# A change to a kernel

A Trainium2 kernel in Tile. Each change is traced through the code before it is run; then its result is given, and at the end why.

## The inputs

From the reference program:

~~~python
D_MODEL = 1024
BATCH = 1
SEQ = 1024
DEPTH = 2
PLE_DIM = 256
N_EVEN = (DEPTH + 1) // 2
N_ODD = DEPTH // 2
A_WIDTH = D_MODEL // 2
A_GROUPS = 4
A_GROUP_DIM = A_WIDTH // A_GROUPS
A_CHUNK = 128
B_HEADS = 4
B_HEAD_DIM = (D_MODEL // 2) // B_HEADS
B_WIDTH = B_HEADS * B_HEAD_DIM
B_CONV = 4
B_CHUNK = 64
C_HEADS = 8
C_HEAD_DIM = D_MODEL // (2 * C_HEADS)
C_VALUE_DIM = 2 * C_HEAD_DIM
Q_BLOCK = 128
D_FF = 4 * D_MODEL
EVEN_IN = 2 * A_WIDTH + 4 * B_WIDTH + 2 * B_HEADS
NORM_EPS = 1e-6
RES_SCALE = 0.5
kernel_name = 'hybrid_gmlp_gdn_diffattn_trunk'
_drawn_inputs = setup_inputs
def setup_inputs(seed: int = 0) -> dict:
    key = jax.random.key(seed)
    ks = jax.random.split(key, 32)
    f32 = jnp.float32
    def normal(k, shape, scale):
        return jax.random.normal(k, shape, f32) * scale
    def gain(k, shape):
        return 1.0 + 0.1 * jax.random.normal(k, shape, f32)
    dt = jnp.exp(jax.random.uniform(ks[9], (N_EVEN, B_HEADS), f32,
                                    minval=math.log(1e-3), maxval=math.log(1e-1)))
    return {
        'x': normal(ks[0], (BATCH, SEQ, D_MODEL), 1.0),
        'p': normal(ks[1], (DEPTH, BATCH, SEQ, PLE_DIM), 1.0),
        'ln_mix_e': gain(ks[2], (N_EVEN, D_MODEL)),
        'w_in_e': normal(ks[3], (N_EVEN, D_MODEL, EVEN_IN), D_MODEL ** -0.5),
        'gmlp_v_gain': gain(ks[4], (N_EVEN, A_WIDTH)),
        'gmlp_ws': normal(ks[5], (N_EVEN, A_GROUPS, A_CHUNK, A_CHUNK), A_CHUNK ** -0.5),
        'gmlp_bs': gain(ks[6], (N_EVEN, A_GROUPS, A_CHUNK)),
        'gdn_conv': normal(ks[7], (N_EVEN, B_CONV, 3 * B_WIDTH), B_CONV ** -0.5),
        'gdn_a_log': jnp.log(jax.random.uniform(ks[8], (N_EVEN, B_HEADS), f32, minval=1.0, maxval=16.0)),
        'gdn_dt_bias': dt + jnp.log(-jnp.expm1(-dt)),
        'gdn_out_gain': gain(ks[10], (N_EVEN, B_HEAD_DIM)),
        'w_out_e': normal(ks[11], (N_EVEN, A_WIDTH + B_WIDTH, D_MODEL), (A_WIDTH + B_WIDTH) ** -0.5 * RES_SCALE),
        'ln_mix_o': gain(ks[12], (N_ODD, D_MODEL)),
        'w_qkv_o': normal(ks[13], (N_ODD, D_MODEL, 3 * C_HEADS * C_VALUE_DIM), D_MODEL ** -0.5),
        'attn_q_gain': gain(ks[14], (N_ODD, C_HEAD_DIM)),
        'attn_k_gain': gain(ks[15], (N_ODD, C_HEAD_DIM)),
        'diff_lambda': normal(ks[16], (N_ODD, 4, C_HEAD_DIM), 0.1),
        'attn_sub_gain': gain(ks[17], (N_ODD, C_VALUE_DIM)),
        'w_out_o': normal(ks[18], (N_ODD, C_HEADS * C_VALUE_DIM, D_MODEL), (C_HEADS * C_VALUE_DIM) ** -0.5 * RES_SCALE),
        'ln_mlp': gain(ks[19], (DEPTH, D_MODEL)),
        'w_mlp1': normal(ks[20], (DEPTH, D_MODEL, D_FF), D_MODEL ** -0.5),
        'w_mlp2': normal(ks[21], (DEPTH, D_FF, D_MODEL), D_FF ** -0.5 * RES_SCALE),
        'ln_ple': gain(ks[22], (DEPTH, D_MODEL)),
        'w_ple_gate': normal(ks[23], (DEPTH, D_MODEL, D_MODEL), D_MODEL ** -0.5),
        'w_ple_proj': normal(ks[24], (DEPTH, PLE_DIM, D_MODEL), PLE_DIM ** -0.5 * RES_SCALE),
    }
def setup_inputs(seed=0):
    import zlib
    import numpy as np
    out = dict(_drawn_inputs(seed))
    spreads = {}
    factors = {'gmlp_v_gain': 3.496,
     'attn_q_gain': 3.067,
     'attn_k_gain': 3.262,
     'ln_ple': 5.002,
     'diff_lambda': 3.143}
    for name, (base, spread) in spreads.items():
        noise = np.random.default_rng([zlib.crc32(name.encode()), seed]).standard_normal(out[name].shape)
        drawn = base * np.exp(spread * noise) if base else spread * noise
        out[name] = __import__('jax').numpy.asarray(drawn.astype(out[name].dtype))
    for name, factor in factors.items():
        out[name] = (out[name] * factor).astype(out[name].dtype)
    return out
~~~

## The kernel

This version passes the check below. Parts that the changes do not touch are left out, as marked.

~~~python
import contextlib
import functools
import itertools
import math
from contextlib import ExitStack
import concourse.bass as bass
import concourse.tile as tile
from concourse import mybir
from concourse.masks import make_identity
F32 = mybir.dt.float32
F32R = mybir.dt.float32r
AF = mybir.ActivationFunctionType
# ... lines 13 to 16 left out
P = 128
D = 1024
S = 1024
KT = D // P
NT = S // P
# ... lines 22 to 25 left out
AHEAD = 7
WB = 12
EARLY = 3000
LAG = 3
# ... lines 30 to 40 stand in the diff
class Ordered:
    def __init__(self, tc):
        self.tc, self.engine = tc, tc.nc.tensor
        self.fill = False
        self.start(0)
    def start(self, lag):
        self.lag, self.last, self.before = lag, None, [None] * lag
        self.floor = None
    def slot(self):
        self.before.append(self.last)
# ... lines 51 to 66 left out
class Weight:
    def __init__(self, T, srcs, nk, m, lo_engine=None, per=2, raws=None):
        self.T, self.srcs, self.nk, self.m, self.per, self.raws = T, srcs, nk, m, per, raws or []
        self.lo_engine = lo_engine or T.nc.vector
        self.tiles = []
        self.pieces = -(-nk // per)
    def split(self, upto=None):
        while len(self.tiles) < min(upto or self.pieces, self.pieces):
            if len(self.raws) == len(self.tiles):
                self.load()
            self.tiles.append(self.T.parts(self.raws[len(self.tiles)], self.lo_engine))
    def load(self):
        ks = slice(len(self.raws) * self.per, min(self.nk, (len(self.raws) + 1) * self.per))
        raw = self.T.raw(ks.stop - ks.start, self.m)
        for ap, c in self.srcs:
            self.T.nc.sync.dma_start(raw[:, :, c : c + ap.shape[1]], ap.rearrange("(k p) m -> p k m", p=P)[:, ks])
        self.raws.append(raw)
    def at(self, k, cols=slice(None)):
        return [x[:, k % self.per, cols] for x in self.tiles[k // self.per]]
class Proj:
    def __init__(self, label, srcs, m, units, n, lo_engine=None):
        self.label, self.srcs, self.m, self.units, self.n, self.lo_engine = label, srcs, m, units, n, lo_engine
class Trunk:
    def __init__(self, tc, ctx):
        self.tc, self.nc = tc, tc.nc
        nc = self.nc
        self.cp = ctx.enter_context(tc.tile_pool(name="const", bufs=1))
        self.wp = ctx.enter_context(tc.tile_pool(name="w", bufs=2))
        self.hp = ctx.enter_context(tc.tile_pool(name="hs", bufs=1))
        ctx.enter_context(tc.tile_pool(name="gap", bufs=1)).tile([P, 8], F32, name="gap")
        self.tp = ctx.enter_context(tc.tile_pool(name="tmp", bufs=TB))
        self.sp = ctx.enter_context(tc.tile_pool(name="small", bufs=2))
# ... lines 99 to 101 left out
        self.dp = ctx.enter_context(tc.tile_pool(name="dram", bufs=1, space=DRAM))
# ... lines 103 to 114 left out
    def nm(self, s):
        self.n += 1
        return f"{s}_{self.n}"
    def tmp(self, cols=HT):
        t = self.tp.tile([P, HT], F32, tag="t", name=self.nm("t"))
        return t if cols == HT else t[:, :cols]
    def slot(self, tag, shape, dt=F32, name="s"):
        return self.rp.tile(shape, dt, tag=tag, name=self.nm(name))
    def aux(self, shape, tag, name):
        return self.ps.tile(shape, F32, tag=tag, name=self.nm(name))
    def mm_ps(self):
        self.turn += 1
        return self.aux([P, HT], self.wide[self.turn % len(self.wide)], "mm")
    def aux_ps(self):
        return self.aux([P, HT], "aux", "aux")
    def raw(self, n, m):
        return self.wp.tile([P, n, m], F32, tag="raw", name=self.nm("raw"), bufs=RB)
    def parts(self, raw, lo_engine):
        hi, lo = (self.wp.tile(list(raw.shape), F32R, tag="w", name=self.nm("w"), bufs=WB) for _ in range(2))
# ... lines 134 to 140 left out
    def stream(self, projs, first=None):
# ... lines 142 to 160 left out
    def mm3(self, ps, a, b, first, last, more=False):
# ... lines 162 to 171 left out
    def split(self, src, hi, lo, lo_engine=None):
        inst = self.nc.scalar.copy(hi, src)
        mark = self.casts.pop(0) if self.casts else None
        if mark:
            self.pe.behind(inst, mark)
        inst = (lo_engine or self.nc.vector).tensor_tensor(lo, src, f32(hi), ALU.subtract)
        if self.first_lo:
            self.pe.behind(inst, self.first_lo)
            self.first_lo = None
        self.split_mark = inst.ins.name
        return hi, lo
# ... lines 183 to 223 left out
    def mlp(self, x, x_tags, gain, w1, w2, gain_next, h_dram, p, last):
# ... lines 225 to 298 left out
        def sums(c):
            s1 = self.slot("B", [P, 2, 2, 256], F32, "s1")
            s1 = [s1[:, i] for i in range(2)]
# ... lines 302 to 335 left out
        def rest(c):
            u, g11 = us.pop(c), g11s.pop(c)
            g12, g21, g22, v, g2 = work()
            s1, s2, s3, a22 = sums(c)
# ... lines 340 to 368 left out
        def chained(c):
            u, g11, x = us.pop(c), g11s.pop(c), xs.pop(c)
            g12, g21, g22, v, g2 = work()
            s1, s2, s3, a22 = sums(c)
# ... lines 373 to 404 left out
        t3, t2, make_t4, make_t1 = operands()
# ... lines 406 to 422 left out
        keep = {}
# ... lines 424 to 429 left out
        def left(n, kt):
# ... lines 431 to 435 left out
            if n == 5:
                s1 = keep[1, kt] = load2(kept(0, kt), 1, 0, kt)
# ... lines 438 to 440 left out
            if n == 3:
                s4 = load2(raw(), 0, 1, kt)
                tt(s4, s4, keep[0, kt], ALU.add)
                return tt(s4, s4, keep[1, kt], ALU.subtract)
            if n == 7:
                s3 = load2(raw(), 1, 0, kt)
# ... lines 447 to 464 left out
        def add(m0, h, ps, done=lambda m, h: None):
# ... lines 466 to 568 left out
    def ple_out(self, pT, acc, gain, wg, wpj, out):
# ... lines 570 to 574 left out
        R = range(4)
# ... lines 576 to 597 left out
        def weight_p(l):
            ws = []
# ... lines 600 to 615 left out
        def projected(i, q, wp, cols=slice(0, HT)):
# ... lines 617 to 627 left out
        def gate(i, q, ps, plus, cols=slice(0, HT)):
# ... lines 629 to 634 left out
        def put(i, l, q, y, pp, pt, cols=slice(0, HT)):
# ... lines 636 to 645 left out
        u.append(self.sp.tile([P, HT], F32, tag="sqs0", name=self.nm("u"), bufs=1))
# ... lines 647 to 650 left out
        u.append(self.sp.tile([P, HT], F32, tag="sqs1", name=self.nm("u"), bufs=1))
        nc.scalar.copy(u[3], pss[3])
        t2 = [self.slot(f"c{8 + k}", [P, HT], F32, "t2") for k in R]
# ... lines 654 to 664 left out
        s1, s2 = ([self.hp.tile([P, HT], F32, tag=f"{n}1{k}", name=self.nm("s")) for k in R] for n in ("hi", "lo"))
# ... lines 666 to 673 left out
        for q in R:
            ps = product(q, a22, t4s)
            w.append(self.slot(f"c{8 + q}", [P, HT], F32, "w"))
            nc.scalar.copy(w[q], ps)
# ... lines 678 to 680 left out
        def make_s3(k):
            z = self.tmp()
            nc.scalar.activation(z, acc[k][1], AF.Copy, scale=gain[:, k : k + 1])
# ... lines 684 to 689 left out
        s1s = left(0, 0, lambda k: s1[k])
# ... lines 691 to 699 left out
        s4s = left(0, 4, lambda k: scaled(s2[k], 4 + k, 0, s2[k], ALU.add))
# ... lines 701 to 703 left out
        for q in R:
            pss.append(product(q, s1s, t1s))
# ... lines 706 to 710 left out
        halves = slice(0, 256), slice(256, HT)
        ys = [gate(0, 3, pss[3], u[3], cols) for cols in halves]
        self.pe.floor = self.pe.mark
        pt = transposed(0, 1, 3)
        for y, cols in zip(ys, halves):
            put(0, 1, 3, y, projected(0, 3, wp, cols), pt, cols)
        self.pe.floor = None
    def idle(self, n):
        for _ in range(n):
            self.pe.matmul(self.unread, lhsT=self.ident, rhs=self.ident, start=True, stop=True)
    def load_x(self, rows, half, gain, h_dram):
# ... lines 722 to 724 left out
        def keep(k, ps):
            xt = self.slot(f"c{k % 4}", [P, HT], F32, "xt")
            (nc.vector.tensor_copy if k % 4 else nc.scalar.copy)(xt, ps)
            nc.sync.dma_start(h_dram[k, :, half * HT : (half + 1) * HT], xt)
# ... lines 729 to 733 left out
        late, his = [], []
        def turn(k, ps, ts):
            for t in ts:
                self.pe.transpose(ps[:, t * P : (t + 1) * P], rows[t][:, k * P : (k + 1) * P], self.ident)
        def bank(k):
            return self.aux([P, HT], "aux" if half else BANKS[k % 4], "aux")
        early = []
        if not half:
            early = [bank(0), bank(1)]
            for ts, n in ((range(2), WAIT[0]), (range(2, 4), WAIT[1])):
                for k in range(2):
                    turn(k, early[k], ts)
# ... lines 746 to 748 left out
        for k in range(KT):
            if early:
                ps = early.pop(0)
            else:
                if not half and k > 3:
                    keep(*late.pop(0))
# ... lines 755 to 757 left out
            self.put_h(k, half, ps, gain[:, k : k + 1])
            his.append(self.hi_mark)
            if not half and k in (1, 3, 5):
                self.casts.append(self.hi_mark)
            late.append((k, ps))
            if half:
                keep(*late.pop())
# ... lines 765 to 770 stand in the diff
            ms = self.sp.tile([P, 4], F32, tag="ms", name=self.nm("ms"))
            nc.vector.tensor_tensor(ms, ss[:, 0], ss[:, 1], ALU.add)
            nc.vector.tensor_scalar(ms, ms, 1.0 / D, EPS, ALU.mult, ALU.add)
            self.take_hs(half, ms)
        while late:
            keep(*late.pop(0))
# ... lines 777 to 801 left out
    def attention(self, w_qkv, w_out, gain_next, h_dram):
# ... lines 803 to 816 left out
        def tok(t):
            return t // 4, slice((t % 4) * P, (t % 4 + 1) * P)
        def proj(label, srcs, t2s, evac):
            def units(w):
                for t2 in t2s:
                    ps = self.mm_ps()
                    for i in range(2):
                        h, c = tok(2 * t2 + i)
                        for k in range(KT):
                            self.mm3(ps[:, 256 * i : 256 * (i + 1)], [x[:, c] for x in hs[h][k]], w.at(k), k == 0, k == KT - 1)
                            if k == 3 or (k == 7 and i == 0):
                                yield None
                    yield evac(t2, ps)
            n = 256 // len(srcs)
            return Proj(label, [(ap, i * n) for i, ap in enumerate(srcs)], 256, units, 4 * len(t2s), nc.gpsimd)
        def proj_qk(hd, qk):
            def evac(t2, ps):
                if not qk:
                    qk.append([self.slot(f"c{2 * (hd % 2) + i}", [P, 4, P], F32, "q") for i in range(2)])
                    qk.append([self.slot(f"c{4 + i}", [P, 4, P], F32, "k") for i in range(2)])
# ... lines 837 to 851 left out
        def proj_v(pr, hf, out):
            def evac(t2, ps):
                if len(out) == pr:
                    out.append(self.slot(f"A{pr % 2}", [P, NT, 256], F32, "v"))
# ... lines 856 to 859 left out
        half = (slice(0, 64), slice(64, P))
        qlow = [self.slot(t, [P, 2, 2 * P], F32R, "ql") for t in ("c13", "d0")]
# ... lines 862 to 895 left out
        class Block:
# ... lines 897 to 906 left out
            def logits(me, r):
# ... lines 908 to 917 left out
                for c in range(nch):
                    k0, k1 = c * HT, min(n, (c + 1) * HT)
# ... lines 920 to 932 left out
            def transpose(me):
                me.aT = []
                for c in range((me.n + HT - 1) // HT):
                    k0, k1 = 4 * c, min(me.b + 1, 4 * c + 4)
# ... lines 937 to 941 left out
            def value(me):
# ... lines 943 to 955 left out
                bs = slice(4 * hf, 4 * hf + 4)
# ... lines 957 to 996 left out
        for _ in range(24):
# ... lines 998 to 1001 left out
        def pump():
            i = state[0] = state[0] + 1
            for (i0, u0), (i1, u1) in zip(marks, marks[1:]):
                if i0 < i <= i1:
                    want = u0 + (u1 - u0) * (i - i0) / (i1 - i0)
                    while state[1] < want:
                        next(fill)
                        state[1] += 1
            if i > TAIL:
                next(tail, None)
        def tails():
            puts = put_halves()
            for hf in range(2):
# ... lines 1015 to 1019 left out
                yield from self.mix_part(hf, KA[hf], w_out, h_dram)
            yield from puts
        tail = tails()
        blocks = []
        for g in range(8 * NB + 2):
            if g < 8 * NB:
                hd, b = divmod(g, NB)
                blocks.append(Block(hd, b))
# ... lines 1028 to 1030 left out
            pump()
# ... lines 1032 to 1035 left out
            pump()
# ... lines 1037 to 1040 left out
            pump()
            if g > 1:
                blocks[g - 2].value()
            pump()
# ... lines 1045 to 1049 left out
        for _ in tail:
            pass
        put_o(7, 0, os[7][0])
        put_o(7, 1, os[7][1])
    def mix_part(self, h, n, w_out, h_dram):
        nc = self.nc
        cols = slice(h * HT, (h + 1) * HT)
        for m in range(KT):
            if m % 2 == 0:
                w = self.weight(w_out[0 : n * P, m * P : (m + 2) * P], n, 256)
            res = self.tmp()
            nc.sync.dma_start(res, h_dram[m, :, cols])
            ps = self.mm_ps()
            for k in range(n):
                self.mm3(ps, w.at(k, slice((m % 2) * P, (m % 2 + 1) * P)), self.mixed[h][k], k == 0, k == n - 1)
# ... lines 1065 to 1067 left out
            nc.sync.dma_start(h_dram[m, :, cols], res)
    def mix_out(self, h, acc, w_out, h_dram, gain_next, k0=0, late=0):
        nc = self.nc
        cols = slice(h * HT, (h + 1) * HT)
        n = KT - k0
# ... lines 1073 to 1075 left out
        if late:
            order[: 2 * n] = sorted(order[: 2 * n], key=lambda o: (o[1] >= n - late, o))
        for m, i in order:
            ml = m % (wide // P)
            if i == 0:
                if ml == 0:
                    w = self.weight(w_out[k0 * P :, m * P : m * P + wide], n, wide, per=512 // wide)
                a = place[m] = acc(m)
                nc.sync.dma_start(a, h_dram[m, :, cols])
                pss[m] = self.mm_ps()
            a, ps = place[m], pss[m]
            k = (i + late) % n
            if h == 1 and k0 and (m, i) == (5, 0):
                self.pe.floor = self.rb_mark
            self.mm3(ps, w.at(k, slice(ml * P, (ml + 1) * P)), self.mixed[h][k0 + k], i == 0, i == n - 1)
# ... lines 1091 to 1096 left out
            nc.sync.dma_start(h_dram[m, :, cols], a)
            yield
        self.sqs_last = self.sqs[h]
        if h == 0:
# ... lines 1101 to 1103 left out
            for m in range(KT):
                a = acc(m)
                inst = nc.vector.scalar_tensor_tensor(a, a, gain_next[:, m : m + 1], self.rb[0], ALU.mult, ALU.mult)
# ... lines 1107 to 1109 left out
                nc.scalar.copy(hi, a)
                lows.append(nc.vector.tensor_tensor(lo, a, f32(hi), ALU.subtract).ins.name)
        yield
# ... lines 1113 to 1119 stand in the diff
        HD = 128
        mk = self.cp.tile([P, 192], F32, name="mk")
        eye, nm1, lm = mk[:, 0:32], mk[:, 32:64], mk[:, 64:192].rearrange("p (l j) -> p l j", j=32)
        carved = [self.slot(f"c{12 + i}", [P, 512], F32, "carved") for i in range(2)]
        used = [0, 0]
        def carve(shape, i=1):
# ... lines 1126 to 1128 left out
            assert used[i] <= 512
# ... lines 1130 to 1140 left out
        aux = self.aux
# ... lines 1142 to 1167 left out
        def gates():
# ... lines 1169 to 1179 left out
            pg = aux([P, 3, NC * G], "aux", "pg")
# ... lines 1181 to 1186 left out
            nc.scalar.copy(hi, pg[:, 0])
            for k in range(2):
                nc.scalar.copy(parts[:, k, 0], f32(hi))
                nc.vector.tensor_tensor(parts[:, k, 1], pg[:, 0], f32(hi), ALU.subtract)
            pt = aux([P, P], "aux", "pgt")
            self.pe.transpose(pt, parts.rearrange("p k q x -> p (k q x)"), self.ident)
            nc.scalar.copy(own[64:P], pt[64:P])
# ... lines 1194 to 1197 left out
        def spatial_weights():
            wsr = self.tmp().rearrange("p (g t) -> p g t", g=G)
            nc.sync.dma_start(wsr, ws.rearrange("g t s -> t g s"))
            pt = aux([P, G, P], "aux", "pws")
# ... lines 1202 to 1206 left out
        def proj_qkv(i, j, hfs):
            def units(w):
                for hf in hfs:
                    if (i, hf) not in qkv:
                        qkv[i, hf] = self.slot(f"A{i + 3 * hf}", [P, G, HT], F32, "qkv")
# ... lines 1212 to 1220 stand in the diff
                        for k in range(0 if first else KT):
                            self.mm3(ps, w.at(k, slice(ml * P, (ml + 1) * P)), hs[hf][k], k == 0, k == KT - 1)
                            if k < KT - 1:
                                yield None
                        cx = self.slot(f"c{10 + m % 2}", [P, 3 + HT], F32, "cx")
                        if hf:
                            nc.vector.tensor_copy(cx[:, 0:3], tails[:, m])
                        else:
                            nc.vector.memset(cx[:, 0:3], 0.0)
                        nc.vector.tensor_tensor(cx[:, 3:], ps, rb[hf], ALU.mult)
                        if not hf:
                            nc.vector.tensor_copy(tails[:, m], cx[:, HT : HT + 3])
                        y = self.tmp()
                        nc.scalar.activation(y, cx[:, 3:], AF.Copy, scale=conv[:, 3, m : m + 1])
                        for tap in range(3):
                            nc.vector.scalar_tensor_tensor(y, cx[:, tap : tap + HT], conv[:, tap, m : m + 1], y, ALU.mult, ALU.add)
                        th = self.tmp()
                        nc.scalar.activation(th, y, AF.Tanh, scale=0.5)
                        nc.vector.scalar_tensor_tensor(qkv[i, hf][:, m % 4], th, 1.0, y, ALU.add, ALU.mult)
                        made.add((i, hf, m % 4))
                        yield None
            c0 = 1024 + i * 512 + j * 256
            return Proj("qkv", [(w_in[:, c0 : c0 + 256], 0)], 256, units, 16 * len(hfs), qkv_lo)
        def proj_tok(label, w, t2, done):
            wide = w.m > 256
            ps = [] if wide else [self.mm_ps()]
            for i in range(2):
                t = 2 * t2 + i
                c = slice((t % 4) * P, (t % 4 + 1) * P)
                if wide:
                    ps.append(self.mm_ps())
# ... lines 1252 to 1256 left out
            yield done(ps if wide else [ps[0][:, 0:256], ps[0][:, 256:512]])
        def proj_z(j):
            def units(w):
                for t2 in range(4):
                    def done(ps):
                        z = self.tmp() if j else self.slot(f"c{2 + t2 % 2}", [P, HT], F32, "z")
                        for i in range(2):
                            if j == 0:
                                nc.vector.tensor_scalar(ba[:, 2 * t2 + i], ps[i][:, 256:264], rt(2 * t2 + i), None, ALU.mult)
                            nc.scalar.activation(z[:, i * 256 : (i + 1) * 256], ps[i][:, 0:256], AF.Copy, scale=rt(2 * t2 + i))
                        th = self.tmp() if j else self.slot(f"c{4 + t2 % 2}", [P, HT], F32, "z")
                        nc.scalar.activation(th, z, AF.Tanh, scale=0.5)
                        nc.vector.scalar_tensor_tensor(z, th, 1.0, z, ALU.add, ALU.mult)
                        nc.gpsimd.tensor_tensor(z.rearrange("p (a d) -> p a d", d=HD), z.rearrange("p (a d) -> p a d", d=HD), bc(og, 4, 1), ALU.mult)
                        nc.sync.dma_start(z_dram[2 * t2 : 2 * t2 + 2, :, j * 256 : (j + 1) * 256].rearrange("t p f -> p t f"), z.rearrange("p (t f) -> p t f", t=2))
                    yield from proj_tok("z", w, t2, done)
                made.add(f"z{j}")
            srcs = [(w_in[:, 2560 + j * 256 : 2816 + j * 256], 0)] + ([(w_in[:, 3072:3080], 256)] if j == 0 else [])
            return Proj("z", srcs, 264 if j == 0 else 256, units, 32, z_lo)
        uv_dram = self.dp.tile([2, NT, P, 512], F32, name="uv_dram")
        def beside(main, side, every, start=0):
            for n, x in enumerate(main):
                if n >= start and n % every == 0:
                    next(side, None)
                yield x
        def proj_uv(col, j):
            def units(w):
                for t2 in range(4):
                    def done(ps):
                        if (col, j) == (0, 1) and t2 < 2:
                            for i in range(2):
                                nc.scalar.activation(guv[0, 0][:, 2 * t2 + i, 256:512], ps[i], AF.Gelu_apprx_tanh, scale=rt(2 * t2 + i))
                            return
                        t = self.tmp()
                        for i in range(2):
                            nc.scalar.activation(t[:, 256 * i : 256 * (i + 1)], ps[i], AF.Gelu_apprx_tanh, scale=rt(2 * t2 + i))
# ... lines 1293 to 1299 stand in the diff
            c0 = col * 512 + j * 256
# ... lines 1301 to 1313 stand in the diff
                for i in range(2):
                    nc.vector.tensor_reduce(mean[:, i], gv[:, 2 * t2 + i].rearrange("p (g d) -> p g d", d=HD), AX.X, ALU.add)
                nc.vector.tensor_scalar(mean, mean, -1.0 / HD, None, ALU.mult)
                sq = self.tmp(HD)
                for i, g, x in part:
                    nc.scalar.activation(sq, x, AF.Square, bias=mean[:, i, g : g + 1], accum_out=var[:, i, g : g + 1])
                nc.vector.tensor_scalar(var, var, 1.0 / HD, EPS, ALU.mult, ALU.add)
                rv = self.sp.tile([P, 2, G], F32, tag="lrv", name=self.nm("rv"))
                nc.gpsimd.tensor_tensor(flat(rv), flat(var), self.mhalf[:, 0:8], ALU.pow)
                nc.vector.tensor_tensor(mean, mean, rv, ALU.mult)
                for i, g, x in part:
                    nc.scalar.activation(x, x, AF.Identity, scale=rv[:, i, g : g + 1], bias=mean[:, i, g : g + 1])
                for i in range(2):
# ... lines 1327 to 1332 stand in the diff
        def gate(hf, hs):
            gu, gv = guv[0, hf], guv[1, hf]
            for t in range(4):
                ps = aux([P, G, HD], "aux", "pgm")
                for i in hs:
                    self.pe.matmul(ps[:, i], lhsT=wT[:, i], rhs=gv[:, t, i * HD : (i + 1) * HD], start=True, stop=True)
                for i in hs:
                    a = gu[:, t, i * HD : (i + 1) * HD]
                    nc.vector.scalar_tensor_tensor(a, ps[:, i], bs[:, i : i + 1], a, ALU.add, ALU.mult)
                yield
            for i in hs:
                pt = aux([P, 4, P], "aux", "pab")
                for t in range(4):
                    self.pe.transpose(pt[:, t], gu[:, t, i * HD : (i + 1) * HD], self.ident)
# ... lines 1347 to 1354 stand in the diff
            yield from gate(0, (2, 3))
        gating = first_gates()
        def second_gates():
            load_u(1)
            yield
            yield from gate(1, range(G))
        def put_ab(hf, k, pt):
            hi = self.hp.tile([P, HT], F32R, tag=f"hi{hf}{k}", name=self.nm("ahi"))
            lo = self.hp.tile([P, HT], F32R, tag=f"lo{hf}{k}", name=self.nm("alo"))
            nc.scalar.copy(hi, flat(pt))
            nc.vector.tensor_tensor(lo, flat(pt), f32(hi), ALU.subtract)
            self.mixed[hf][k] = (hi, lo)
# ... lines 1367 to 1373 stand in the diff
                yield
        spill = self.dp.tile([NC, 2, P, G * P], F32, name="spill")
        diag = self.dp.tile([2, 2, 2, NC // 2, G, 32, 32], F32, name="diag")
# ... lines 1377 to 1380 left out
        def blocks(d, u, rows, cols, n=slice(None)):
            return d[u, n, rows, cols].rearrange("n i j -> i n j")
        nbe = small["nbe"]
        def part(i, c):
            hf = c // 4
            assert all((i, hf, m) in made for m in range(G))
            return qkv[i, hf][:, :, slice((c % 4) * P, (c % 4 + 1) * P)]
# ... lines 1388 to 1392 left out
        def keep(c, i, t):
            nc.sync.dma_start(spill[c, i], flat(t))
# ... lines 1395 to 1398 left out
        def scale(hf):
            cs = slice(4 * hf, 4 * hf + 4)
            rk = inverse_length(flat(lengths[hf]), "rk", 4).rearrange("p (c h) -> p c h", h=G)
            sc = scales[hf] = self.sp.tile([P, 4, G], F32, tag="sc", name=self.nm("sc"), bufs=2)
            nc.vector.scalar_tensor_tensor(sc, rk, -1.0, rk, ALU.mult, ALU.mult)
            nc.vector.tensor_tensor(sc, sc, beta[:, cs], ALU.mult)
            nc.vector.tensor_tensor(nbe[:, cs], sc, ec[:, cs], ALU.mult)
            nc.vector.tensor_tensor(hb[:, cs], hb[:, cs], rk, ALU.mult)
        def keys(c):
            k = part(1, c)
            pt = aux([P, G, P], "tr", "pk")
# ... lines 1410 to 1418 left out
            keep(c, 1, kt)
            if c % 4 == 3:
                scale(c // 4)
        def decay(c):
            w = sums[:, 1, (c % 4) * P : (c % 4 + 1) * P]
            nc.scalar.activation(w, own, AF.Copy, scale=in_chunk[:, c])
            pd = aux([P, G, P], "aux", "pd")
            self.pe.matmul(flat(pd), lhsT=w, rhs=flat(others), start=True, stop=True)
            for other in (1, -1):
                e = ring[:, c % 4] if other > 0 else self.slot(("c2", "c3", "c6", "d0")[c % 4], [P, G, P], F32, "dec")
                nc.scalar.activation(e, pd, AF.Exp, scale=float(other))
                nc.gpsimd.affine_select(e, e, pattern=[[0, G], [-other, P]], base=0, channel_multiplier=other, compare_op=ALU.is_gt if other > 0 else ALU.is_ge, fill=0.0)
            keep(c, 0, e)
        def system(c):
            am, k, sc = ring[:, c % 4], part(1, c), scales[c // 4][:, c % 4]
            pp = aux([P, G, P], "tr" if c > 3 else "aux", "pkk")
            for h in range(G):
                self.pe.matmul(pp[:, h], lhsT=k[:, h], rhs=k[:, h], start=True, stop=True)
            for h in range(G):
                nc.vector.scalar_tensor_tensor(am[:, h], pp[:, h], sc[:, h : h + 1], am[:, h], ALU.mult, ALU.mult)
            for b in range(4):
                z = slice(32 * b, 32 * b + 32)
                nc.sync.dma_start(diag[c % 2, b % 2, b // 2, c // 2].rearrange("h i j -> i h j"), am[z, :, z])
            nc.sync.dma_start(of_chunk(am_dram, c), am)
        sys, low = {}, (slice(0, 64), slice(64, P))
        quad = [[slice(64 * u + 32 * i, 64 * u + 32 * i + 32) for i in range(2)] for u in range(2)]
        def solve():
# ... lines 1446 to 1450 left out
            for u, p in itertools.product(range(2), range(2)):
                nc.sync.dma_start(ay[p][quad[u][1]], blocks(am_dram, u, slice(64 * p + 32, 64 * p + 64), slice(64 * p, 64 * p + 32)))
            xt = self.slot("A0", [P, 2, 16, 64], F32, "xts")
            nc.gpsimd.memset(xt.rearrange("p a n j -> p (a n j)"), 0.0)
            for u in range(2):
                nc.sync.dma_start(blocks(xt_dram, u, low[1], low[0]), xt[low[u], 0])
            a64 = [self.slot(n, [P, 8, 64], F32, "a64") for n in ("c1", "c6")]
            for i, u in itertools.product(range(2), range(2)):
                nc.sync.dma_start(a64[i][low[u]], blocks(am_dram, u, low[1], low[0], slice(8 * i, 8 * i + 8)))
# ... lines 1460 to 1476 left out
            sys.update(dt=dt, d=a, x=x, xt=xt, ay=ay, a64=a64)
        def merge():
            dt, d, xt, ay, a64 = (sys[n] for n in ("dt", "d", "xt", "ay", "a64"))
            xn = flat(sys["x"]).rearrange("p (n j) -> p n j", j=64)
            halves = [slice(16 * p, 16 * p + 16) for p in range(2)]
# ... lines 1482 to 1487 left out
            py = [aux([P, 16, 32], "tr", "py") for _ in range(2)]
            for p in (1, 0):
                for n, u in itertools.product(range(16), range(2)):
                    z0, z1 = quad[u]
                    product(py[p][z0, n], lhsT=ay[p][z1, n], rhs=dt[z1, 16 * p + n])
                for u in range(2):
                    z0 = quad[u][0]
                    if p:
                        nc.vector.tensor_copy(ay[p][z0], py[p][z0])
                    else:
                        inst = nc.scalar.copy(ay[p][z0], py[p][z0])
                last = self.pe.mark
            for u in range(2):
                nc.gpsimd.memset(xn[quad[u][0], :, 32:64], 0.0)
            for i, u in itertools.product((1, 0), range(2)):
                nc.scalar.copy(xt[quad[u][i], 1, :, 32 * i : 32 * i + 32], dt[quad[u][i], halves[1]])
            for i, u in itertools.product(range(2), range(2)):
                self.pe.behind(nc.scalar.copy(xn[quad[u][i], :, 32 * i : 32 * i + 32], d[quad[u][i], halves[0]]), inst.ins.name)
            for i, u in itertools.product((1, 0), range(2)):
                self.pe.behind(nc.scalar.copy(xt[quad[u][i], 0, :, 32 * i : 32 * i + 32], dt[quad[u][i], halves[0]]), inst.ins.name)
            yield
            for p in range(2):
                pz = aux([P, 16, 32], "aux", "pz")
                for n, u in itertools.product(range(16), range(2)):
                    z0 = quad[u][0]
# ... lines 1513 to 1519 stand in the diff
                    nc.sync.dma_start(blocks(xt_dram, u, low[p], low[p]), xt[low[u], p])
            yield
            yt = self.slot("B", [P, 2, 8, 64], F32, "yt")
            for i in range(2):
                py = aux([P, 8, 64], "tr", "py")
                for n, u in itertools.product(range(8), range(2)):
                    product(py[low[u], n], lhsT=a64[i][low[u], n], rhs=xt[low[u], 1, 8 * i + n])
                (nc.vector.tensor_copy if i else nc.scalar.copy)(yt[:, i], py)
# ... lines 1528 to 1530 left out
            for i in (1, 0):
                pz = aux([P, 8, 64], "aux", "pz")
                for n, u in itertools.product(range(8), range(2)):
                    product(pz[low[u], n], lhsT=xn[low[u], 8 * i + n], rhs=yt[low[u], i, n])
                last = self.pe.mark
                (nc.vector.tensor_copy if i else nc.scalar.copy)(z[:, i], pz)
                for u in range(2):
                    nc.sync.dma_start(blocks(xt_dram, u, low[0], low[1], slice(8 * i, 8 * i + 8)), z[low[u], i])
            yield
        mid = {}
        def prep(c):
# ... lines 1542 to 1544 left out
            xt = self.slot(f"c{4 + c % 2}", [P, G, P], F32, "xt")
            nc.sync.dma_start(xt, of_chunk(xt_dram, c))
            yield
            pt = aux([P, G, P], "tr", "pv")
# ... lines 1549 to 1555 left out
            pt = aux([P, G, P], "tr", "pq")
            for h in range(G):
                self.pe.transpose(pt[:, h], q[:, h], self.ident)
            sq = self.slot(("d0", "c6")[c % 2], [P, G, HD], F32, "sq")
# ... lines 1560 to 1564 left out
            pp = aux([P, G, P], "sc", "pkq")
# ... lines 1566 to 1569 left out
            mid[c] = [xt, k, kt, vb, nbe[:, c], q, qk, rq]
            yield
        def step(c, st):
            xt, k, kt, vb, nbe, q, qk, rq = mid.pop(c)
            pk = aux([P, G, HD], "sc", "pks")
# ... lines 1575 to 1578 left out
            po = aux([P, G, HD], "sc", "po1")
# ... lines 1580 to 1582 left out
            nc.vector.tensor_tensor(o, po, bc(ec[:, c], HD), ALU.mult)
            yield
            pv = aux([P, G, HD], "sc", "pvn")
            for h in range(G):
# ... lines 1587 to 1592 stand in the diff
                for h in range(G):
                    self.pe.matmul(pu[:, h], lhsT=kt[:, h], rhs=vn[:, h], start=True, stop=True)
                st2 = self.slot(f"c{7 + (c + 1) % 2}", [P, G, HD], F32, "state")
                for h in range(G):
                    nc.vector.scalar_tensor_tensor(st2[:, h], st[:, h], etot[:, c, h : h + 1], pu[:, h], ALU.mult, ALU.add)
                states.append(st2)
            po = aux([P, G, HD], "sc", "po2")
# ... lines 1600 to 1602 left out
            outs.append((c, o, vn, rq))
            yield
        def emit_out(c, o, vn, rq):
# ... lines 1606 to 1617 left out
            assert "z1" in made
            nc.sync.dma_start(vn, z_dram[c].rearrange("p (h d) -> p h d", d=HD))
            nc.gpsimd.tensor_tensor(o, o, vn, ALU.mult)
            closed.append(c)
        def mixing():
            t = []
            def acc(m):
                if m % 4 == 0 and len(t) == m // 4:
                    t.append(self.slot(("A1", "A0")[m // 4], [P, 4, HT], F32, "acc"))
# ... lines 1627 to 1629 left out
            yield from beside(self.mix_out(0, acc, w_out, h_dram, gain_next, late=G), side, 4, 16)
            for _ in side:
                yield
            self.x0 = [acc(m) for m in range(KT)]
        states = [state]
        fill = itertools.chain(self.stream([
            proj_qkv(1, 0, (0,)), proj_qkv(2, 0, (0,)), proj_qkv(1, 1, (0, 1)), proj_z(0),
# ... lines 1637 to 1643 stand in the diff
            nonlocal done
            self.pe.fill = True
            while done < n:
                next(fill, None)
                done += 1
                if done % 5 == 0:
# ... lines 1650 to 1657 stand in the diff
        for t, ap in ((dtb, dt_bias), (nea, a_log), (og, o_gain)):
            nc.sync.dma_start(t, ap.partition_broadcast(P))
        nc.vector.tensor_scalar(og, og, 0.5, None, ALU.mult)
        for _ in rest_of_x:
            pass
        pump(96)
# ... lines 1664 to 1668 left out
        pump(108)
        def run(g, slot=True):
            with self.tc.high_priority(EARLY):
                end = next(g, 1)
            if not end and slot:
                self.pe.slot()
        def out():
            with self.tc.high_priority(EARLY):
                while outs:
                    emit_out(*outs.pop(0))
# ... lines 1679 to 1681 left out
        def chunk(st, front, n, parts=SLOTS):
            gens = dict(s=st, p=front)
            for what, units in zip(parts, share(n, len(parts))):
# ... lines 1685 to 1689 left out
                pump(done + units)
# ... lines 1691 to 1694 left out
        for i, n in enumerate(share(FILLA, len(SYSTEMS))):
            with self.tc.high_priority(EARLY):
                for what in SYSTEMS[i].split():
                    dict(k=keys, d=decay, s=system)[what[0]](int(what[1]))
            self.pe.slot()
            pump(done + n)
        for n in share(FILLB, 10):
            next(solver)
# ... lines 1703 to 1708 stand in the diff
        f = prep(0)
        run(f, False)
        chunk(none, f, FILLD, ("", "p", "", ""))
# ... lines 1712 to 1719 left out
        while outs:
            emit_out(*outs.pop(0))
        for _ in fill:
            pass
        for _ in put_b(1):
            pass
def trunk(tc, x, p, ln_mix_e, w_in_e, gmlp_v_gain, gmlp_ws, gmlp_bs, gdn_conv, gdn_a_log, gdn_dt_bias, gdn_out_gain,
          w_out_e, ln_mix_o, w_qkv_o, attn_q_gain, attn_k_gain, diff_lambda, attn_sub_gain, w_out_o, ln_mlp, w_mlp1,
          w_mlp2, ln_ple, w_ple_gate, w_ple_proj, masks, out):
    with ExitStack() as ctx:
        T = Trunk(tc, ctx)
        nc = tc.nc
        h_dram = T.dp.tile([KT, P, S], F32, name="h_dram")
        xs = x[0].rearrange("(h u t p) f -> h u p t f", h=2, u=2, p=P)
        def rows(half):
            tiles = [T.slot(("A1", "A2", "A4", "A5")[2 * half + u], [P, 2, D], F32, "x") for u in range(2)]
            n = 2 * D // HT if half == 0 else 2
            for c in range(n):
                cols = slice(c * D // n, (c + 1) * D // n)
                for u in range(2):
                    queue = nc.scalar if half == 0 and c < 2 and u else nc.sync
                    queue.dma_start(tiles[u][:, :, cols], xs[half, u, :, :, cols])
                if half == 0:
                    first.load()
            return [tiles[t // 2][:, t % 2] for t in range(4)]
        cols = T.cp.tile([P, P], F32, name="cols")
        vr = T.tmp()
        T.unread = T.aux([P, P], "sc", "idle")
        T.idle(IDLE)
        first = Weight(T, [(w_in_e[0][:, 1536:1792], 0)], KT, 256)
        nc.scalar.dma_start(vr[0:8, 0:P], ln_mix_e[0].rearrange("(k p) -> k p", p=P))
        x0 = rows(0)
        pt = T.aux_ps()
        T.pe.transpose(pt[:, 0:8], vr[0:8, 0:P], T.ident[0:8, 0:8])
        T.first_lo = nc.vector.tensor_copy(cols[:, 0:8], pt[:, 0:8]).ins.name
        gain = [cols[:, i : i + 8] for i in (0, 8, 24, 40, 16, 32)]
# ... lines 1756 to 1766 stand in the diff
            nc.sync.dma_start(vr[24:40, 0:P], ln_ple.rearrange("l (k p) -> (l k) p", p=P))
            nc.sync.dma_start(vr[40:48, 0:P], ln_mix_o[0].rearrange("(k p) -> k p", p=P))
            nc.sync.dma_start(vr[48:96, 0:P], gdn_conv[0].rearrange("t (m p) -> (t m) p", p=P))
            nc.sync.dma_start(vr[96:100, 0:P], gmlp_bs[0])
            pt = T.aux_ps()
# ... lines 1772 to 1778 stand in the diff
            accs = [None] * 4
            def acc_of(m, h):
                i = 2 * h + m // 4
                if accs[i] is None:
                    accs[i] = T.slot(f"A{i}", [P, 4, HT], F32, "acc")
                return accs[i][:, m % 4]
            if layer:
                T.new_hs()
                for _ in T.mix_out(0, lambda m: acc_of(m, 0), w_out_o[0], h_dram, gain[4], KA[0]):
                    pass
            for _ in T.mix_out(1, lambda m: acc_of(m, 1), (w_out_e, w_out_o)[layer][0], h_dram, gain[3 * layer + 1], KA[1] * layer):
                pass
            x = [[acc_of(m, 0) for m in range(KT)] if layer else T.x0, [acc_of(m, 1) for m in range(KT)]]
            T.wide = ("mm", "tr", "aux", "sc")
            acc, pT = T.mlp(x, (("A0", "A1") if layer else ("A1", "A0"), ("A2", "A3")), gain[3 * layer + 1], w_mlp1[layer], w_mlp2[layer], gain[3 * layer + 2], h_dram, p[layer, 0], layer == 1)
            T.wide = ("mm", "sc" if layer else "tr")
            if layer:
                T.ple_out(pT, acc, gain[5], w_ple_gate[1], w_ple_proj[1], out[0])
                break
            T.ple(pT, acc, w_ple_gate[0], w_ple_proj[0], gain[3], h_dram)
            T.wide = ("mm",)
            T.attention(w_qkv_o[0], w_out_o[0], gain[4], h_dram)
_INS = ['x', 'p', 'ln_mix_e', 'w_in_e', 'gmlp_v_gain', 'gmlp_ws', 'gmlp_bs', 'gdn_conv', 'gdn_a_log', 'gdn_dt_bias',
        'gdn_out_gain', 'w_out_e', 'ln_mix_o', 'w_qkv_o', 'attn_q_gain', 'attn_k_gain', 'diff_lambda', 'attn_sub_gain',
# ... lines 1803 to 1812 left out
def kernel(**inputs):
# ... lines 1814 to 1816 left out
    from concourse import mybir as _mybir
    from concourse.bass_utils import run_bass_kernel_spmd as _run
    nc = _bacc.Bacc("TRN2", target_bir_lowering=False, num_devices=1)
    arrays, args = {}, []
    for name in _INS + ['masks']:
        a = _np.ascontiguousarray(inputs[name]) if name != 'masks' else _masks()
        arrays[f"in_{name}_dram"] = a
        args.append(nc.dram_tensor(f"in_{name}_dram", a.shape, _mybir.dt.from_np(a.dtype), kind="ExternalInput").ap())
    for i, (shape, dtype) in enumerate(_OUTS):
        dt = _mybir.dt.from_np(_np.dtype(dtype))
        args.append(nc.dram_tensor(f"out_{i}_dram", shape, dt, kind="ExternalOutput").ap())
# ... lines 1828 to 1831 left out
~~~

## The check

Each version is built for the chip and then run in the instruction-level simulator with its race detector on. The run must end, and the outputs must be finite and agree with the reference within bounds. A version can fail by a data race, a semaphore race, a deadlock, NaN or inf, wrong values, a read of memory that it has not written, or a refusal by the build. The simulator fills memory that was never written with NaN and refuses most reads of bytes that still belong to an earlier tile. Tile gives a tile its slot at its first write; tiles of one tag take their slots in the order in which the code first writes them, while other ready work may be reordered; a deadlock over slots is found when the kernel is built. The race detector takes semaphore waits and drains, with what follows from them, as order. Queue order serves between TensorE's matmuls and transposes, except in the row-tile case below; on another engine it does not order a compute instruction's write after an earlier compute instruction's read, whatever the distance. It also counts as data races, when nothing orders them, two engines on one PSUM bank and 32-partition quadrant, reads included; two matmuls from different row tiles of one tiling mode into one bank and quadrant; and two Pool instructions in which different Q7 cores both read or both write the same 16 partitions, the cores being counted from each operand's start partition. A wait on an engine's compute instruction covers its earlier compute instructions. Most reads of SBUF or PSUM bytes last written under another tensor's name are refused, padding included.

## Change 1, to the kernel above

~~~diff
--- before.py
+++ after.py
@@ -30,11 +30,11 @@
 KA = (6, 5)
 MARKS = ((64, 50), (192, 144), (223, 168))
 TAIL = 220
-FILLA, FILLB, FILLC, FILLD = 62, 36, 28, 29
+FILLA, FILLB, FILLC, FILLD = 62, 36, 27, 29
 IDLE = 6
-WAIT = 5, 1
+WAIT = 3, 1
 BANKS = "aux", "aux", "tr", "tr"
-SYSTEMS = "k0 k1,k2 k3 d0,d1 s0,d2 s1 k4,d3 s2 k5,s3 k6 k7 d4,d5 s4,d6 s5,d7 s6,s7,,,,,".split(",")
+SYSTEMS = "k0 k1,k2 k3 d0,d1 s0,d2 s1 k4,d3 s2 k5,s3 k6 k7,d4 d5,d6 s4,d7 s5,s6,s7,,,,".split(",")
 FILLS = (20, 20, 20, 20, 26, 26, 28, 28)
 def f32(ap):
     return ap.bitcast(F32)
@@ -765,6 +765,8 @@
                 if k % 4 > 1:
                     squares(k // 4, k % 2)
             yield
+        while len(late) > 2:
+            keep(*late.pop(0))
         with contextlib.nullcontext() if half else self.tc.high_priority(EARLY):
             for i in range(0 if half else 4):
                 squares(i // 2, i % 2)
@@ -1113,7 +1115,7 @@
     def normed(self, a, m, h, gain):
         self.nc.vector.scalar_tensor_tensor(a, a, gain[:, m : m + 1], self.rb[h], ALU.mult, ALU.mult)
         return a
-    def even_mix(self, first, rows_of_rest, rest_of_x, w_in, ws, bs, conv, a_log, dt_bias, v_gain, o_gain, masks, w_out, gain_next, h_dram):
+    def even_mix(self, first, x_first, rows_of_rest, rest_of_x, w_in, ws, bs, conv, a_log, dt_bias, v_gain, o_gain, masks, w_out, gain_next, h_dram):
         nc = self.nc
         NC = NT
         G = 4
@@ -1212,9 +1214,13 @@
                     first = (i, hf, j) == (1, 0, 0)
                     pss = [self.mm_ps() for _ in range(2)] if first else []
                     for k, ml in itertools.product(range(KT), range(2)) if first else ():
+                        if k and ml == 0:
+                            next(x_first)
                         self.mm3(pss[ml], w.at(k, slice(ml * P, (ml + 1) * P)), hs_first[k], k == 0, k == KT - 1)
                         if k < KT - 1:
                             yield None
+                    for _ in x_first if first else ():
+                        pass
                     for ml in range(2):
                         m = i * 4 + j * 2 + ml
                         ps = pss[ml] if first else self.mm_ps()
@@ -1293,7 +1299,7 @@
                         nc.sync.dma_start(uv_dram[col, 2 * t2 : 2 * t2 + 2, :, j * 256 : (j + 1) * 256].rearrange("t p f -> p t f"), t.rearrange("p (t f) -> p t f", t=2))
                     yield from proj_tok("uv", w, t2, done)
             def with_gates(w):
-                yield from beside(units(w), gating, 2, 0 if j else 24)
+                yield from beside(units(w), gating, 2, 0 if j else 20)
                 if j:
                     for _ in gating:
                         yield None
@@ -1301,13 +1307,14 @@
             return Proj("uv", [(w_in[:, c0 : c0 + 256], 0)], 256, units if col else with_gates, 32, uv_lo)
         guv = {}
         def norm_v(hf):
-            assert len(closed) >= 4
+            assert len(closed if hf else valued) >= 4
             gv = guv[1, hf] = self.slot(("A2", "A0")[hf], [P, 4, 512], F32, "guv")
             vg = self.slot("c10", [P, 512], F32, "vg")
             nc.sync.dma_start(vg, v_gain.partition_broadcast(P))
             for t2 in range(2):
-                ts = slice(2 * t2, 2 * t2 + 2)
-                nc.sync.dma_start(gv[:, ts], uv_dram[1, 4 * hf + 2 * t2 : 4 * hf + 2 * t2 + 2].rearrange("t p f -> p t f"))
+                nc.sync.dma_start(gv[:, 2 * t2 : 2 * t2 + 2], uv_dram[1, 4 * hf + 2 * t2 : 4 * hf + 2 * t2 + 2].rearrange("t p f -> p t f"))
+            yield
+            for t2 in range(2):
                 mean = self.sp.tile([P, 2, G], F32, tag="lmean", name=self.nm("mean"))
                 var = self.sp.tile([P, 2, G], F32, tag="lvar", name=self.nm("var"))
                 part = [(i, g, gv[:, 2 * t2 + i, g * HD : (g + 1) * HD]) for i in range(2) for g in range(G)]
@@ -1327,6 +1334,7 @@
                     nc.vector.tensor_tensor(gv[:, 2 * t2 + i], gv[:, 2 * t2 + i], vg, ALU.mult)
                 yield
         def load_u(hf):
+            assert len(closed) >= 4
             gu = guv[0, hf] = self.slot(("A1", "A2")[hf], [P, 4, 512], F32, "guv")
             h1 = (256, 512)[hf]
             nc.sync.dma_start(gu[:, :, 0:h1], uv_dram[0, 4 * hf : 4 * hf + 4, :, 0:h1].rearrange("t p f -> p t f"))
@@ -1347,8 +1355,8 @@
                 put_ab(hf, i, pt)
                 yield
         def first_gates():
+            yield from norm_v(0)
             load_u(0)
-            yield from norm_v(0)
             yield from put_b(0)
             yield from norm_v(1)
             yield from gate(0, (0, 1))
@@ -1367,7 +1375,7 @@
         def put_b(hf):
             assert len(closed) >= 4 * (hf + 1)
             for i in range(G):
-                pt = aux([P, 4, P], "aux", "pab")
+                pt = aux([P, 4, P], ("aux", "sc")[hf * (1 - i % 2)], "pab")
                 for t in range(4):
                     self.pe.transpose(pt[:, t], qkv[0, hf][:, i, t * P : (t + 1) * P], self.ident)
                 put_ab(hf, 4 + i, pt)
@@ -1513,7 +1521,7 @@
                     product(pz[z0, n], lhsT=d[z0, 16 * p + n], rhs=ay[p][z0, n])
                 last = self.pe.mark
                 for u in range(2):
-                    nc.vector.tensor_copy(xt[quad[u][0], p, :, 32:64], pz[quad[u][0]])
+                    (nc.scalar.copy if p else nc.vector.tensor_copy)(xt[quad[u][0], p, :, 32:64], pz[quad[u][0]])
                 for u in range(2 * (p == 0)):
                     nc.vector.transpose(xn[quad[u][1], :, 0:32], pz[quad[u][0]])
                 for u in range(2):
@@ -1587,6 +1595,7 @@
                 self.pe.matmul(pv[:, h], lhsT=xt[:, h], rhs=vb[:, h], start=True, stop=True)
             vn = k
             nc.scalar.copy(vn, pv)
+            valued.append(c)
             yield
             if c < NC - 1:
                 pu = aux([P, G, HD], "sc", "pst")
@@ -1637,7 +1646,7 @@
             proj_qkv(1, 0, (1,)), proj_qkv(2, 1, (0, 1)),
             proj_uv(1, 0), proj_uv(1, 1), proj_qkv(2, 0, (1,)), proj_qkv(0, 0, (0,)), proj_qkv(0, 1, (0, 1)),
             proj_z(1), proj_qkv(0, 0, (1,)), proj_uv(0, 0), proj_uv(0, 1)], first), mixing())
-        closed = []
+        closed, valued = [], []
         outs = []
         done = 0
         def pump(n):
@@ -1650,8 +1659,10 @@
                     next(rest_of_x, None)
             self.pe.fill = False
         pump(2)
+        next(rows_of_rest)
+        pump(16)
         self.wide = ("mm", "sc")
-        rows_of_rest()
+        next(rows_of_rest, None)
         for t, c in ((U, 0), (V, P), (mk, 2 * P)):
             nc.sync.dma_start(t, masks[:, c : c + t.shape[1]])
         pump(64)
@@ -1703,6 +1714,8 @@
             self.pe.slot()
             pump(done + n)
         next(solver, None)
+        self.pe.slot()
+        pump(done + 1)
         self.wide = ("mm",)
         merger = merge()
         chunk(none, merger, FILLC, "pppp")
@@ -1756,11 +1769,13 @@
         conv = cols[:, 48:96].rearrange("p (t m) -> p t m", m=12)
         lam_init = 0.8 - 0.6 * math.exp(-0.3)
         T.new_hs()
-        for _ in T.load_x(x0, 0, gain[0], h_dram):
-            pass
+        x_first = T.load_x(x0, 0, gain[0], h_dram)
+        for _ in range(2):
+            next(x_first)
         x1 = []
         def rows_of_rest():
             x1.extend(rows(1))
+            yield
             vr = T.tmp()
             nc.vector.memset(vr[:, 0:P], 0.0)
             nc.sync.dma_start(vr[8:24, 0:P], ln_mlp.rearrange("l (k p) -> (l k) p", p=P))
@@ -1772,7 +1787,7 @@
             T.pe.transpose(pt[:, 0:P], vr[:, 0:P], T.ident)
             nc.vector.tensor_copy(cols[:, 8:], pt[:, 8:P])
         rest = T.load_x(x1, 1, gain[0], h_dram)
-        T.even_mix(first, rows_of_rest, rest, w_in_e[0], gmlp_ws[0], cols[:, 96:100], conv, gdn_a_log[0], gdn_dt_bias[0], gmlp_v_gain[0], gdn_out_gain[0], masks, w_out_e[0], gain[1], h_dram)
+        T.even_mix(first, x_first, rows_of_rest(), rest, w_in_e[0], gmlp_ws[0], cols[:, 96:100], conv, gdn_a_log[0], gdn_dt_bias[0], gmlp_v_gain[0], gdn_out_gain[0], masks, w_out_e[0], gain[1], h_dram)
         T.attn_consts(attn_q_gain[0], attn_k_gain[0], diff_lambda[0], attn_sub_gain[0], lam_init)
         for layer in range(2):
             T.wide = ("mm", "tr")
~~~

### Trace

1. The hunks, in the diff's order.
 - Constants: FILLC 28 to 27, WAIT 5 to 3, and SYSTEMS regrouped.
 - `load_x`: early `keep` calls down to two entries of `late`, before the squares.
 - `even_mix`: a new generator argument `x_first`.
 - `proj_qkv`: `next(x_first)` between the k trips of the first projection, then a drain of it.
 - `with_gates`: start 24 to 20.
 - `norm_v`: the assert on `valued` for hf 0, both loads hoisted, one more yield. `load_u`: a new assert.
 - `first_gates`: `norm_v(0)` before `load_u(0)`.
 - `put_b`: PSUM tag "sc" for i = 0 and 2 when hf is 1.
 - `merge`: the p = 1 evacuation moves to ScalarE.
 - `step`: `valued.append(c)`.
 - Start-up: `next(rows_of_rest)`, `pump(16)`, then `next(rows_of_rest, None)`; `pump(done + 1)` after the solver.
 - `trunk`: two steps of `x_first`; `rows_of_rest` is split by a yield between `rows(1)` and the filling of `cols[:, 8:]`.

2. SYSTEMS. The old list has ten named groups (the last is `s7`) and five empty ones, 15. The new one has eleven named and four empty, 15. Each `s` still follows its `d` and `k`: `s3` is in group 6 and `d7` in group 9, so ring slot 3 is read before it is rewritten; `s0` is in group 3 and `d4` in group 7. `k7`, which calls `scale(1)`, is in group 6 and `s4` in group 8. This closes. FILLC loses one unit and `pump(done + 1)` puts one back.

3. `merge`. At p = 1 `nc.scalar.copy` reads `pz[quad[u][0]]`, fp32 PSUM, into SBUF at partitions 0 and 64. ScalarE may read PSUM. `nc.vector.transpose` runs only at p = 0, as `range(2 * (p == 0))` is empty otherwise. Could ScalarE and VectorE meet in one bank and quadrant? The `pz` of each p is its own tile, and Tile orders two engines on one bank. Closed.

4. `put_b`. `("aux", "sc")[hf * (1 - i % 2)]` gives "aux" throughout for hf 0, and "sc", "aux", "sc", "aux" for hf 1. The tile is 4 * 128 * 4 = 2048 bytes, one bank, under an existing tag. Closed.

5. `norm_v(0)`. Slot A2 held `qkv[2, 0]`, the values of chunks 0 to 3. `valued.append(c)` follows the `pv` matmuls, which read `vb`, so the reads of those values are emitted by then. A1 is taken by `load_u`, still under `closed >= 4`. From start 20 with every 2, norm_v takes n = 20, 22, 24 and `load_u` falls at n = 26, later than the old 24. `proj_uv(0, 1)` then finds `guv[0, 0]`. Whether four chunks are valued by n = 20 depends on left-out lines; no fault shows.

6. `x_first`. Two steps run in `trunk`, then one at ml = 0 of each of k = 1 to 7: nine in all. The printed `load_x` yields once per k, eight times. Would the ninth `next` raise StopIteration inside a generator? With one further yield in lines 746 to 748 the count fits exactly: step 2 gives k = 0 and the step at trip k gives `hs_first[k]`. Those lines are left out, so this stays open.

7. The interleave with `rest_of_x`. `if done % 5 == 0: next(rest_of_x, None)` fires at done = 5, 10 and 15 during the first projection. `x1` is filled by `next(rows_of_rest)` before `pump(16)`, so the rows exist. With the extra yield of step 6, half 1's k = 0 is issued at done = 10, after the k = 4 step has issued `keep` of half 0's k = 0 into c0. The order on c0 and on "aux" is then acyclic. Without that yield it would come at done = 5, ahead of that `keep`, and a cycle over c0 and "aux" could form. This also rests on the left-out lines.

8. What does `pump(16)` emit? It calls `next(fill, None)` until done is 16. The first projection is `proj_qkv(1, 0, (0,))`, declared with 16 units. Its yields: `if k < KT - 1: yield None` for k = 0 to 6 and ml = 0, 1 gives 14. At k = 7 there is none. `for ml in range(2)` then has `range(0 if first else KT)` empty, so each ml goes straight to its post-processing and `yield None`: yields 15 and 16. The pump points agree with one unit per yield: 16 + 16 + 32 = 64 for the first three projections is `pump(64)`, and `proj_z(0)` adds 32 for `pump(96)`. So the last two calls of `pump(16)` emit the post-processing for m = 0 and 1 of i = 1, that is m = 4 and 5.

9. What does that post-processing read?
 - `nc.vector.tensor_tensor(cx[:, 3:], ps, rb[hf], ALU.mult)` reads `rb[0]`, made by `take_hs` when `x_first` is stepped before it. Closed.
 - `tails` is written here first. Closed.
 - `nc.scalar.activation(y, cx[:, 3:], AF.Copy, scale=conv[:, 3, m : m + 1])` reads `conv`, which is `cols[:, 48:96].rearrange("p (t m) -> p t m", m=12)`. For m = 4 this is column 48 + 36 + 4 = 88. The three taps read columns 52, 64 and 76.

10. Who writes those columns? `first_lo` comes from `tensor_copy(cols[:, 0:8], pt[:, 0:8])`, columns 0 to 7 only. Columns 8 and up come from `nc.vector.tensor_copy(cols[:, 8:], pt[:, 8:P])`, in the part of `rows_of_rest` after its new `yield`. The first `next(rows_of_rest)` stops at that yield, right after `x1.extend(rows(1))`. The second, `next(rows_of_rest, None)`, comes after `pump(16)`. The `gdn_conv` DMA into `vr[48:96]` is in the same second part.

11. Can scheduling rescue it? Tile draws dependencies in the order in which the code emits instructions. The ScalarE read of column 88 is emitted before the copy that writes it, so the copy becomes the later write and waits for the read. The read finds no writer under the name `cols` at those columns. Before the change `pump(2)` covered only k = 0 (two matmul units), and `rows_of_rest()` then ran whole, so `conv` was filled before unit 15. The stream wrapper (lines 142 to 160) is left out; only a lag of two units in it would move both reads past the fill, and nothing printed suggests one.

12. Weighing. The hunks of steps 2 to 5 appear sound. Step 6 leaves a generator count, and step 7 a possible slot cycle, both dependent on left-out lines. The strongest finding on printed lines is steps 8 to 11: the convolution coefficients in `cols[:, 48:96]` are read by units 15 and 16 before their only writer is emitted. The forecast is a read of SBUF that was never written, at the first ScalarE activation with `scale=conv[:, 3, 4:5]`.

Verdict before the run: it reads memory that it has not written, or goes out of bounds (chance of passing: 27 in 100).

### Result

The version read memory that it had not written, or went out of bounds.

~~~text
RuntimeError: Attempt to read data for sbuf tensor cols_94 (id: 10) accessed memory that's uninitialized
~~~

## Trying a fix

Steps 8 to 10 found it: the message's `cols` (printed as `cols_94`) is the tile whose columns 8 and up lack a writer when units 15 and 16 read `conv`. Stopping at unit 14 places the second `next(rows_of_rest, None)` before both reads and keeps the split.

~~~diff
--- before.py
+++ after.py
@@ -1661,5 +1661,5 @@
         pump(2)
         next(rows_of_rest)
-        pump(16)
+        pump(14)
         self.wide = ("mm", "sc")
         next(rows_of_rest, None)
~~~

Fourteen units end at k = 6, so the column copy is emitted before the k = 7 trip and the convolution. The drain of `x_first` now follows `pt` of `rows_of_rest`, which takes an "aux" bank while k = 4 and 5 still hold theirs. Their `keep` calls come later but need nothing from `pt`, so no cycle shows. Left-out ordering in `Ordered` and `take_hs` is the remaining risk. Chance of passing: 79 in 100.

The patched version passed the check.

The run confirms that with `pump(14)` the constants are in place before every read of `conv`; the patched version was not run on a chip. The patch cures the fault: the copy is now emitted ahead of both reads. It gives up little: units 15 and 16 come after the second part of `rows_of_rest` and the mask loads, while both generators stay. That `Ordered` and `take_hs` would not interfere was a guess in the forecast. No hunk was tested alone.

## Why change 1 failed

The rule that a read must follow a write comes from the check and the message; that the early read gets no wait follows from dependencies being drawn in the order in which the code emits instructions. Before the change, the whole of `rows_of_rest` ran right after `pump(2)`, which protected the later units. A chip would be harmed too: nothing orders the read after the copy, so the convolution could be scaled by whatever SBUF held.

The trace in hindsight. The forecast was right. Steps 8 to 11 decided it: the unit count, the columns read, and the writer behind the new `yield`; the counts in steps 8 to 10 hold when redone. Steps 5, 6, 7 and 11 leaned on left-out lines: the chunks valued by n = 20, a further yield in `load_x`, the order on c0 and "aux", and the stream wrapper. The result fits a wrapper that does not delay the reads past the fill. The patched version leaves all nine `next(x_first)` calls, and the steps of `rest_of_x` at done = 5 and 10, as they were, and it passed, so the suspected StopIteration and slot cycle are no faults there.

To carry over. When a setup routine becomes a generator and work is pumped between its steps, count which units that pump emits and check that every constant they read, through views such as `conv` too, has its writer emitted earlier.
